# A change to a kernel

A Trainium2 kernel in Tile. Each change is traced through the code before it is run; then its result is given, and at the end why.

## The inputs

From the reference program:

~~~python
D_MODEL = 1024
BATCH = 1
SEQ = 1024
DEPTH = 1
RWKV_HEAD_DIM = 64
RWKV_DIM = D_MODEL // 2
RWKV_HEADS = RWKV_DIM // RWKV_HEAD_DIM
DECAY_LORA = 64
AAA_LORA = 64
GN_EPS = 64e-5
NSA_HEAD_DIM = 64
NSA_DIM = D_MODEL // 2
NSA_Q_HEADS = NSA_DIM // NSA_HEAD_DIM
NSA_KV_GROUPS = 2
NSA_GROUP_SIZE = NSA_Q_HEADS // NSA_KV_GROUPS
NSA_KV_DIM = NSA_KV_GROUPS * NSA_HEAD_DIM
CMP_BLOCK = 32
CMP_STRIDE = 16
CMP_HIDDEN = 256
SEL_BLOCK = 64
N_SELECT = 16
WINDOW = 512
Q_BLOCK = 128
ROPE_THETA = 500000.0
ROPE_DIM = NSA_HEAD_DIM // 4
MEM_LEN = 256
X_HEADS = 4
X_HEAD_DIM = D_MODEL // X_HEADS
D_FF = 2816
CONV_WIDTH = 3
LN_EPS = 1e-5
ALPHA = (2 * DEPTH) ** 0.25
BETA = (8 * DEPTH) ** -0.25
NEG = -1e30
BIG = 1e30
RWKV_COLS = 3 * RWKV_DIM + DECAY_LORA + AAA_LORA
NSA_COLS = NSA_DIM + 6 * NSA_KV_DIM + 3 * NSA_Q_HEADS
GATE_COLS = 2 * D_MODEL
N_IN = RWKV_COLS + NSA_COLS + GATE_COLS
kernel_name = 'hybrid_rwkv7_nsa_deepnorm_layer'
_first_inputs = setup_inputs
~~~

The reference program's inputs, by name, type and shape:

~~~text
x: float32 [1, 1024, 1024]
mem: float32 [1, 256, 1024]
w_in: float32 [1, 1024, 5016]
rwkv_mu: float32 [1, 1664]
rwkv_w0: float32 [1, 512]
rwkv_w2: float32 [1, 64, 512]
rwkv_a0: float32 [1, 512]
rwkv_a2: float32 [1, 64, 512]
rwkv_k_k: float32 [1, 512]
rwkv_k_a: float32 [1, 512]
rwkv_r_k: float32 [1, 8, 64]
rwkv_gn_g: float32 [1, 512]
rwkv_gn_b: float32 [1, 512]
nsa_pe_k: float32 [1, 32, 64]
nsa_pe_v: float32 [1, 32, 64]
nsa_ck_w1: float32 [1, 2048, 256]
nsa_ck_w2: float32 [1, 256, 64]
nsa_cv_w1: float32 [1, 2048, 256]
nsa_cv_w2: float32 [1, 256, 64]
merge_p_a: float32 [1, 512, 1024]
merge_p_b: float32 [1, 512, 1024]
mix_w_o: float32 [1, 1024, 1024]
ln1_g: float32 [1, 1024]
ln1_b: float32 [1, 1024]
xa_wq: float32 [1, 1024, 1024]
xa_wk: float32 [1, 1024, 1024]
xa_wv: float32 [1, 1024, 1024]
xa_wo: float32 [1, 1024, 1024]
ln2_g: float32 [1, 1024]
ln2_b: float32 [1, 1024]
ffn_w_up: float32 [1, 1024, 5632]
ffn_conv_w: float32 [1, 3, 5632]
ffn_conv_b: float32 [1, 5632]
ffn_w_down: float32 [1, 2816, 1024]
ln3_g: float32 [1, 1024]
ln3_b: float32 [1, 1024]
~~~

## The kernel

This version passes the check below. Parts that the changes do not touch are left out, as marked.

~~~python
import math
from contextlib import ExitStack
import numpy as np
import concourse.bass as bass
import concourse.tile as tile
from concourse import mybir
from concourse._compat import with_exitstack
F32 = mybir.dt.float32
F32R = mybir.dt.float32r
AF = mybir.ActivationFunctionType
OP = mybir.AluOpType
AX = mybir.AxisListType
PSUM = bass.MemoryType.PSUM
DRAM = bass.MemoryType.DRAM
P = 128
D = 1024
T = 1024
NT = T // P
HALF = 512
RC = 512
NSA0 = 3 * RC + 128
NSA_COLS = 512 + 6 * 128 + 24
GATE0 = NSA0 + NSA_COLS
FF = 2816
NF = FF // P
CH = 64
NC8 = HALF // CH
MEM = 256
ALPHA = 2.0 ** 0.25
LN_EPS = 1e-5
GN_EPS = 64e-5
DEC = math.exp(-0.5)
NEG = -1e30
X_SCALE = 256.0 ** -0.5
WUNIT = 1024
BRANCHES = (1, 2, 0)
AHEAD = 3
PB = 4
PSPLIT = "ggv"
FILL = (1, 0.9, 0.95, 0.95, 0.95, 0.95, 0.95, 0.95)
FILL0 = 0
PLAN = "mmmmmmmm" "aaaa" "a" "aaaammmm" "mmmmaaaa" "aaaa" "aa" "mmmmaama" "mmaa" "a" "maaammmm" + "aaaam" * 5
LAG = 3
GT = 8
XQ = 3
LC, LS = (2, 2)
GATES1 = (1, 1, 1, 1, 1, 1, 2, 4)
C_ONES = 0
C_GM = 128
C_M16 = 256
C_SCAN = 320
C_COS = C_SCAN + HALF
C_SIN = C_COS + P
C_CAU = C_SIN + P
C_TAIL = C_CAU + P
C_CMP = C_TAIL + P
C_CAUT = C_CMP + T
C_TAILT = C_CAUT + P
C_ANY = C_TAILT + P
C_HOT = C_ANY + 1
C_ID = C_HOT + 3
C_N = C_ID + P
# ... lines 63 to 81 left out
    half = 8
# ... lines 83 to 90 left out
def bc(ap, n):
    return ap[:, None, :].to_broadcast([ap.shape[0], n, ap.shape[1]])
class Act:
    def __init__(self, new, name, nk=8):
        self.h, self.l = [], []
        for a in range(2):
            self.h.append([new([P, 4, HALF], F32R, f"{name}h{a}{b}") for b in range(nk // 4)])
            self.l.append([new([P, 4, HALF], F32R, f"{name}l{a}{b}") for b in range(nk // 4)])
    def mov(self, k, half):
        return self.h[half][k // 4][:, k % 4, :], self.l[half][k // 4][:, k % 4, :]
    def sta(self, k, tt):
        half, q = divmod(tt, 4)
        s = slice(q * P, q * P + P)
        return self.h[half][k // 4][:, k % 4, s], self.l[half][k // 4][:, k % 4, s]
@with_exitstack
def layer_kernel(ctx: ExitStack, tc, I, out, cst):
    nc = tc.nc
    const = ctx.enter_context(tc.tile_pool(name="const", bufs=1))
    sm = ctx.enter_context(tc.tile_pool(name="sm", bufs=4))
    drp = ctx.enter_context(tc.tile_pool(name="drp", bufs=1, space=DRAM))
    cur = {}
    turn = {}
    def opened(name, side="left"):
        st = ExitStack()
        ctx.callback(st.close)
        return st, st.enter_context(tc.tile_pool(name=name, bufs=1, side=side, reuse_waits="tile"))
    def banks(name, **roles):
        if "psum" in cur:
            cur["psum"][0].close()
        st = ExitStack()
        ctx.callback(st.close)
        cur["psum"] = st, st.enter_context(tc.tile_pool(name=name, bufs=1, space=PSUM, reuse_waits="tile"))
        cur["banks"] = roles
    def stt(shape, dt=F32, name="st"):
        return cur["st"].tile(shape, dt, tag="st", name=name, bufs=cur["nst"])
    def b8(shape, dt=F32, name="b8"):
        if "plan" in cur:
            p, n = cur[next(cur["plan"])]
            return p.tile(shape, dt, tag="a8", name=name, bufs=n)
        return cur["b8"].tile(shape, dt, tag="a8", name=name, bufs=cur["n8"])
    def in_turn(key, xs):
        turn[key] = turn.get(key, -1) + 1
        return xs[turn[key] % len(xs)]
    def bank(role, name):
        b = in_turn(role, cur["banks"][role])
        return cur["psum"][1].tile([P, HALF], F32, tag=f"b{b}", name=name, bufs=1)
    def pg(name="pg"):
        return bank("g", name)
    def pss(name="pss"):
        return bank("s", name)
    def pst(name="pst"):
        return bank("t", name)
    def pso(name="pso"):
        return bank("o", name)
    V, S, G, PE, SP = nc.vector, nc.scalar, nc.gpsimd, nc.tensor, nc.sync
    ident = const.tile([P, P], F32, name="ident")
    SP.dma_start(ident, cst[:, C_ID:C_ID + P])
    _, wa = opened("wa", "right")
# ... lines 149 to 152 left out
    epsln = const.tile([P, 1], F32, name="epsln")
    V.memset(epsln, LN_EPS)
    epsgn = const.tile([P, 1], F32, name="epsgn")
    V.memset(epsgn, GN_EPS)
    def mm3(o, lh, ll, rh, rl, start, stop):
        PE.matmul(o, lh, rh, start=start, stop=False)
        PE.matmul(o, lh, rl, start=False, stop=False)
        PE.matmul(o, ll, rh, start=False, stop=stop)
    def split(src, h, l):
        S.activation(h, src, AF.Copy)
        V.tensor_sub(l, src, h.bitcast(F32))
    class W:
        def __init__(self, ku):
            self.ku, self.h, self.l = ku, [], []
        def at(self, k, c, m):
            u, q = divmod(k, self.ku)
            return self.h[u][:, q, c:c + m], self.l[u][:, q, c:c + m]
    def wload(pieces, kt=8):
        n = sum(p.shape[1] for p in pieces)
        w = W(min(kt, WUNIT // n))
        for k0 in range(0, kt, w.ku):
            ku = min(w.ku, kt - k0)
            wp = in_turn("w", cur["w"])
            raw = wp.tile([P, ku, n], F32, tag="raw", bufs=1, name="raw")
            h = wp.tile([P, ku, n], F32R, tag="wh", bufs=2, name="wh")
            l = wp.tile([P, ku, n], F32R, tag="wl", bufs=2, name="wl")
            o = 0
            for p in pieces:
                m = p.shape[1]
                SP.dma_start(raw[:, :, o:o + m], p[k0 * P:(k0 + ku) * P].rearrange("(k p) n -> p k n", p=P))
                o += m
            split(raw, h, l)
            w.h.append(h)
            w.l.append(l)
        return w
    def gemmT(o, w, cc, act, half, m=P, nk=8):
        for k in range(nk):
            mm3(o, *w.at(k, cc, m), *act.mov(k, half), k == 0, k == nk - 1)
    def gemmN(o, act, tt, w, cc, n, nk=8):
        for k in range(nk):
            mm3(o, *act.sta(k, tt), *w.at(k, cc, n), k == 0, k == nk - 1)
    def to_T(src, tt, act):
        half, q = divmod(tt, 4)
        for kh in range(2):
            pt = pst("toT").rearrange("p (k t) -> p k t", t=P)
            for k in range(4):
                PE.transpose(pt[:, k, :], src[:, (kh * 4 + k) * P:(kh * 4 + k + 1) * P], ident)
            sl = slice(q * P, q * P + P)
            split(pt, act.h[half][kh][:, :, sl], act.l[half][kh][:, :, sl])
    win = I["w_in"][0]
    x = I["x"][0]
    xT = Act(lambda sh, dt, n: xp.tile(sh, dt, name=n), "xT")
    xts = []
    def x_load(n):
        for _ in range(n):
            tt = len(xts)
            xt = p0.tile([P, D], F32, tag="xt", name="xt", bufs=6)
            SP.dma_start(xt, x[tt * P:(tt + 1) * P, :])
            xts.append(xt)
# ... lines 212 to 214 left out
    NV = 13 + 28 + 44 + 132 + 32
    pv = const.tile([P, NV], F32, name="pv")
# ... lines 217 to 222 left out
    for gi, grp in enumerate(groups):
        n = sum(r for _, r in grp)
        rows = p0.tile([P, P], F32, name=f"rows{gi}")
# ... lines 226 to 240 left out
    def pc(name, i):
        return pv[:, col[name] + i:col[name] + i + 1]
    ya = drp.tile([RC, T], F32, name="ya")
    yb = drp.tile([512, T], F32, name="yb")
    gscr = drp.tile([2048, T], F32, name="gscr")
    rawn = drp.tile([T, NSA_COLS], F32, name="rawn")
    cso = p0.tile([P, 2 * P], F32, name="cso")
    SP.dma_start(cso, cst[:, C_COS:C_CAU])
    def nsa_proj(cc, n, scale, nh, w=None, ahead=lambda tt: None):
        w = w or wload([win[:, NSA0 + cc:NSA0 + cc + n]])
        for tt in range(NT):
# ... lines 252 to 259 left out
            a = p0.tile([P, nh, 16], F32, name="rpa", tag="rpa", bufs=2)
            b = p0.tile([P, nh, 16], F32, name="rpb", tag="rpb", bufs=2)
# ... lines 262 to 266 left out
    rows_h = [slice(0, 64), slice(64, 128)]
    KHc = [const.tile([P, 64], F32R, name=f"KHc{g}") for g in range(2)]
    KLc = const.tile([67, 2, 64], F32R, name="KLc")
    VC = const.tile([P, 2, 130], F32R, name="VC")
# ... lines 271 to 274 left out
    def windows(cc, pe):
        blk = b8([P, 16, 2, 63], name="blk")
        for g in range(2):
            ev = p0.tile([P, 4, 2, 64], F32, name="ev", tag="ev", bufs=2)
# ... lines 279 to 291 left out
    def compress(bh, bl, w1, w2, is_k):
        ps = pg("cm")
# ... lines 294 to 299 left out
        w2s = sm.tile([P, 2, 64], F32, name="w2s", tag="w2s", bufs=1)
        SP.dma_start(w2s, I[w2][0].rearrange("(j p) d -> p j d", p=P))
        ps = pst("hT").rearrange("p (j i) -> p j i", i=256)
# ... lines 303 to 322 left out
    kscr = drp.tile([D, MEM], F32, name="kscr")
    vscr = drp.tile([MEM, D], F32, name="vscr")
    memh = p0.tile([P, 8, MEM], F32R, name="memh")
    meml = p0.tile([P, 8, MEM], F32R, name="meml")
    def mem_T():
        for mt in range(2):
            m = p0.tile([P, D], F32, tag="xt", name="mem", bufs=6)
            SP.dma_start(m, I["mem"][0][mt * P:(mt + 1) * P, :])
            for kh in range(2):
                pt = pst("mT").rearrange("p (k t) -> p k t", t=P)
                for k in range(4):
                    PE.transpose(pt[:, k, :], m[:, (kh * 4 + k) * P:(kh * 4 + k + 1) * P], ident)
                ms = slice(mt * P, mt * P + P)
                split(pt, memh[:, kh * 4:kh * 4 + 4, ms], meml[:, kh * 4:kh * 4 + 4, ms])
    def mem_k(j):
        w = wload([I["xa_wk"][0][:, j * 256:(j + 1) * 256]])
        for q in range(2):
            ps = pg("mk")
            for k in range(8):
                mm3(ps[:, :MEM], *w.at(k, q * P, P), memh[:, k], meml[:, k], k == 0, k == 7)
            t = stt([P, MEM], name="mks")
            S.activation(t, ps[:, :MEM], AF.Copy)
            SP.dma_start(kscr[j * 256 + q * P:j * 256 + q * P + P, :], t)
    def mem_v(j):
        w = wload([I["xa_wv"][0][:, j * 256:(j + 1) * 256]])
        for mt in range(2):
            ms = slice(mt * P, mt * P + P)
            ps = pg("mv")
            for k in range(8):
                mm3(ps[:, :256], memh[:, k, ms], meml[:, k, ms], *w.at(k, 0, 256), k == 0, k == 7)
            t = stt([P, 256], name="mvs")
            S.activation(t, ps[:, :256], AF.Copy)
            SP.dma_start(vscr[ms, j * 256:(j + 1) * 256], t)
# ... lines 356 to 360 left out
    om = const.tile([P, 17], F32, name="om")
# ... lines 362 to 365 left out
    hbias = const.tile([P, 8], F32, name="hbias")
# ... lines 367 to 386 left out
    def gate_parts():
        while gq:
            j = gq.pop(0)
            w = wload([win[:, GATE0 + j * P:GATE0 + (j + 1) * P]])
            for half in range(2):
# ... lines 392 to 396 left out
                t = cur["st"].tile([P, HALF], F32, tag="gst", name="gst", bufs=1)
# ... lines 398 to 400 left out
    gates = gate_parts()
    def gate_chunk(n=16):
        for _ in range(n):
            next(gates, None)
    scope0.close()
    r_scope, rp = opened("rp")
    cur.update(st=rp, w=[wa])
    banks("ps1", g=[0, 1], s=[2, 3, 6], b=[4], c=[5], o=[7])
    csr = rp.tile([P, C_COS], F32, name="csr")
    SP.dma_start(csr, cst[:, 0:C_COS])
    ones = csr[:, C_ONES:C_ONES + P]
    gmask = csr[:, C_GM:C_GM + P]
    lw = rp.tile([P, RC], F32, name="lw")
    SP.dma_start(lw[0:64, :], I["rwkv_w2"][0])
    SP.dma_start(lw[64:128, :], I["rwkv_a2"][0])
    def e2(name):
        return rp.tile([P, HALF], F32, tag="e", name=name, bufs=9)
    def ex(name):
        return rp.tile([P, HALF], F32, tag="ex", name=name, bufs=6)
    def et(name):
        return rp.tile([P, HALF], F32, tag="et", name=name, bufs=2)
    def ey(name):
        return rp.tile([P, HALF], F32, tag="ey", name=name, bufs=2)
    def ew(name):
        return rp.tile([P, HALF], F32, tag="ew", name=name, bufs=2)
    def ec(name):
        return rp.tile([P, HALF], F32, tag="ec", name=name, bufs=2)
    def k4(name, dt=F32):
        return rp.tile([P, NC8, 2, CH], dt, tag="k4", name=name, bufs=8)
    def k8(name):
        return rp.tile([P, NC8, 2, 2, CH], F32, tag="k8", name=name, bufs=2)
    def kd(name):
        return rp.tile([P, NC8, 2, CH], F32, tag="kd", name=name, bufs=2)
    LO = rp.tile([P, T], F32, name="LO")
    def shifted(ps, dst, idx, half, last):
        S.activation(dst, ps, AF.Identity, scale=om[:, idx:idx + 1])
        V.scalar_tensor_tensor(dst[:, 1:HALF], ps[:, 0:HALF - 1], pc("rwkv_mu", idx), dst[:, 1:HALF], op0=OP.mult, op1=OP.add)
        if half == 0:
            V.tensor_copy(last, ps[:, HALF - 1:HALF])
        else:
            V.scalar_tensor_tensor(dst[:, 0:1], last, pc("rwkv_mu", idx), dst[:, 0:1], op0=OP.mult, op1=OP.add)
    def project(w, cc, idx, dsts):
        last = sm.tile([P, 1], F32, name="last", tag="last", bufs=4)
        for half in range(2):
            ps = pg("prj")
            gemmT(ps, w, cc, xT, half)
            shifted(ps, dsts[half], idx, half, last)
    def inv_norm(sq, bank_, tile_, scale, eps):
        ps = bank_("vs")
        for b in range(4):
            PE.matmul(ps[:, 2 * b:2 * b + 2], sq[:, b * P:(b + 1) * P], ones[:, 0:P:64], start=True, stop=True)
        rs = sm.tile([P, 8], F32, name="rs", tag="rs", bufs=2)
        if eps is None:
            V.tensor_scalar(rs, ps[:, 0:8], scale, 1e-24, op0=OP.mult, op1=OP.max)
            S.activation(rs, rs, AF.Sqrt)
        else:
            S.activation(rs, ps[:, 0:8], AF.Sqrt, scale=scale, bias=eps)
        V.reciprocal(rs, rs)
        w = tile_("w")
        S.activation(w.rearrange("p (a d) -> p a d", d=64), rs[:, :, None].to_broadcast([P, 8, 64]), AF.Copy)
        ps = bank_("bc")
        for b in range(4):
            PE.transpose(ps[:, b * P:(b + 1) * P], w[:, b * P:(b + 1) * P], ident)
        return ps
    zvs = {}
    def rwkv_half(hp, half, X):
        Xr, Xk, Xv = X
        AG, CU, ET, E2, E3 = (e2(n) for n in ("AG", "CU", "ET", "E2", "E3"))
        lo = LO[:, half * HALF:(half + 1) * HALF]
        cs_ = slice(hp * P, hp * P + P)
        ps = pss("pw")
# ... lines 472 to 474 left out
        S.activation(E3, ps, AF.Tanh, scale=0.5, bias=hbias[:, hp:hp + 1])
        G.tensor_scalar(E3, E3, 0.5, 0.5, op0=OP.mult, op1=OP.add)
        S.activation(AG, ps2, AF.Tanh, scale=0.5, bias=hbias[:, 4 + hp:5 + hp])
        G.tensor_scalar(AG, AG, 0.5, 0.5, op0=OP.mult, op1=OP.add)
        r8 = lambda a: a.rearrange("p (c t) -> p c t", t=CH)
        V.tensor_tensor_scan(CU, csr[:, C_SCAN:C_SCAN + HALF], E3, 0.0, op0=OP.mult, op1=OP.add)
        S.activation(ET, CU, AF.Exp, scale=-DEC)
        S.activation(E2, CU, AF.Exp, scale=DEC)
        G.tensor_tensor(E3, CU, E3, op=OP.subtract)
        S.activation(E3, E3, AF.Exp, scale=-DEC)
        TMP, KKN = e2("TMP"), e2("KKN")
        S.activation(TMP, Xk, AF.Square, scale=pc("rwkv_k_k", hp))
        ps = inv_norm(TMP, pss, ew, 64.0, None)
        V.scalar_tensor_tensor(KKN, Xk, pc("rwkv_k_k", hp), ps, op0=OP.mult, op1=OP.mult)
        KP, BH, KH = e2("KP"), e2("BH"), e2("KH")
        S.activation(KP, AG, AF.Identity, scale=pc("rwkv_k_a", hp), bias=om[:, 13 + hp:14 + hp])
        G.tensor_tensor(KP, KP, Xk, op=OP.mult)
        V.tensor_tensor(BH, KKN, AG, op=OP.mult)
        V.tensor_tensor(BH, BH, E2, op=OP.mult)
        V.tensor_tensor(KH, KP, E2, op=OP.mult)
        WC = sm.tile([P, NC8, 1], F32, name="WC", tag="WC", bufs=3)
        G.tensor_copy(WC, r8(ET)[:, :, CH - 1:CH])
        BB, KB_ = e2("BB"), e2("KB")
        wc = r8(ET)[:, :, CH - 1:CH].to_broadcast([P, NC8, CH])
        G.tensor_tensor(r8(BB), r8(BH), wc, op=OP.mult)
        G.tensor_tensor(r8(KB_), r8(KH), wc, op=OP.mult)
        TMP, BV = e2("TMP2"), ec("BV")
        V.scalar_tensor_tensor(TMP, Xr, pc("rwkv_r_k", hp), KP, op0=OP.mult, op1=OP.mult)
        ps = pss("pbo")
        PE.matmul(ps, ones, TMP, start=True, stop=True)
        V.scalar_tensor_tensor(BV, ps, 64.0, Xv, op0=OP.mult, op1=OP.mult)
        AMR = k8("AMR")
        for h, rw in enumerate(rows_h):
            V.scalar_tensor_tensor(AMR[rw, :, 0, h, :], r8(KKN[rw]), -1.0, r8(E3[rw]), op0=OP.mult, op1=OP.mult)
            V.tensor_tensor(AMR[rw, :, 1, h, :], r8(Xr[rw]), r8(ET[rw]), op=OP.mult)
        GB, KS, SV, ZV = k4("GB"), k4("KS"), k4("SV"), k4("ZV")
        zvs[hp, half] = ZV
        if half == 0:
            for h, rw in enumerate(rows_h):
                G.memset(ZV[rw, 0, h, :], 0.0)
        for j in range(2):
            ps = pss("gb").rearrange("p (c a t) -> p c a t", a=2, t=CH)
            for ci in range(4):
                c = 4 * j + ci
# ... lines 519 to 526 left out
            for h in range(2):
                rx = rows_h[1 - h]
                m = gmask[rx].rearrange("p (a t) -> p a t", a=2)[:, None].to_broadcast([64, 4, 2, CH])
                V.tensor_tensor(AMR[rx, 4 * j:4 * j + 4, :, h, :], ps[rx], m, op=OP.mult)
        for src, flip, dsts in ((BB, 0, (KS,)), (KB_, 1, (KS,)), (Xv, 1, (ZV, SV))):
            ps = pss("tr").rearrange("p (c n) -> p c n", n=P)
            for c in range(4):
                PE.transpose(ps[:, c, :], src[:, c * P:(c + 1) * P], ident)
            if src is Xv:
                mv = sm.tile([P, 4, 2], F32, name="vm", tag="vm", bufs=2)
                V.tensor_reduce(mv, ps.rearrange("p c (h d) -> p c h d", h=2), axis=AX.X, op=OP.add)
            for q, rq in enumerate(rows_h):
                for h in range(2):
                    ro = rows_h[1 - h] if flip else rows_h[h]
                    for dst in dsts:
                        o, i = dst[ro, q:NC8:2, h, :], ps[rq, :, h * 64:h * 64 + 64]
                        if src is Xv:
                            m = mv[rq, :, h][:, :, None].to_broadcast([64, 4, 64])
                            V.scalar_tensor_tensor(o, m, -1.0 / 64, i, op0=OP.mult, op1=OP.add)
                        else:
                            S.activation(o, i, AF.Copy)
        LT = GB[:, :, 0, :]
        d1 = drp.tile([8, NC8, 16, 16], F32, name="d1", tag="d1", bufs=2)
        d2 = drp.tile([2, 8, NC8, 16, 16], F32, name="d2", tag="d2", bufs=2)
# ... lines 551 to 554 left out
        LB = rp.tile([64, 16, 16], F32, name="LB", tag="LB", bufs=1)
        SP.dma_start(LB, d1.rearrange("a c s t -> (a c) s t"))
        DB = rp.tile([64, 2, 16, 16], F32, name="DB", tag="DB", bufs=1)
        G.memset(DB[:, 0], 0.0)
        G.memset(DB[:, 0].rearrange("p a b -> p (a b)")[:, 0:256:17], 1.0)
        tmp = rp.tile([64, 240], F32, name="stmp", tag="stmp", bufs=1)
# ... lines 561 to 566 left out
        UU, DD, EE = r8(et("UU")), r8(et("DD")), kd("EE")
        QQ = UU
        G.memset(DD, 0.0)
        G.memset(EE, 0.0)
        for hb in range(8):
            r0 = (hb // 4) * 64 + (hb % 4) * 16
            cc = (hb % 4) * 16
            for w in range(2):
                SP.dma_start((DD, EE[:, :, hb // 4, :])[w][r0:r0 + 16, :, cc:cc + 16], d2[w, hb].rearrange("c s t -> s c t"))
        G.tensor_tensor(UU, LT, bc(csr[:, C_M16:C_M16 + 64], NC8), op=OP.mult)
        yield
        ps = bank("b", "q1").rearrange("p (c d) -> p c d", d=CH)
        for c in range(NC8):
            for rw in rows_h:
                PE.matmul(ps[rw, c, :], UU[rw, c], DD[rw, c], start=True, stop=True)
        S.activation(QQ, ps, AF.Copy)
        ps = bank("b", "d1").rearrange("p (c d) -> p c d", d=CH)
        for c in range(NC8):
            for h in range(2):
                a = slice(h * 64, h * 64 + 32)
                PE.matmul(ps[a, c, 0:32], EE[a, c, h, 0:32], QQ[a, c, 0:32], start=True, stop=True)
        for h in range(2):
            a = slice(h * 64, h * 64 + 32)
            V.tensor_tensor(DD[a, :, 0:32], DD[a, :, 0:32], ps[a, :, 0:32], op=OP.add)
        ps = bank("b", "e1").rearrange("p (c d) -> p c d", d=CH)
        for c in range(NC8):
            for h, rw in enumerate(rows_h):
                PE.matmul(ps[rw, c, :], QQ[rw, c], EE[rw, c, h], start=True, stop=True)
        for h, rw in enumerate(rows_h):
            V.tensor_tensor(EE[rw, :, h], EE[rw, :, h], ps[rw], op=OP.add)
        ps = bank("b", "q2").rearrange("p (c d) -> p c d", d=CH)
        for c in range(NC8):
            for h in range(2):
                a, b = slice(h * 64, h * 64 + 32), slice(h * 64 + 32, h * 64 + 64)
                PE.matmul(ps[b, c, 0:32], LT[a, c, 32:64], DD[a, c, 0:32], start=True, stop=True)
        for h in range(2):
            b = slice(h * 64 + 32, h * 64 + 64)
            S.activation(QQ[b, :, 0:32], ps[b, :, 0:32], AF.Copy)
        ps = bank("b", "e2").rearrange("p (c d) -> p c d", d=CH)
        for c in range(NC8):
            for h in range(2):
                a, b = slice(h * 64, h * 64 + 32), slice(h * 64 + 32, h * 64 + 64)
                PE.matmul(ps[a, c, 0:32], QQ[b, c, 0:32], EE[b, c, h, 32:64], start=True, stop=True)
        for h in range(2):
            a = slice(h * 64, h * 64 + 32)
            V.tensor_copy(EE[a, :, h, 32:64], ps[a, :, 0:32])
        yield
        nxt = zvs.get((hp, half + 1))
        pair = lambda t: t.rearrange("p h d -> p (h d)")
        for c in range(NC8):
            ps = bank("c", "x")
            PE.matmul(ps[:, 0:P], pair(AMR[:, c, 0]), pair(ZV[:, c]), start=True, stop=True)
            XS = sm.tile([P, P], F32, name="XS", tag="XS", bufs=2)
            V.tensor_copy(XS, ps[:, 0:P])
            ps = bank("c", "sa")
            PE.matmul(ps[:, 0:P], pair(EE[:, c]), XS, start=True, stop=True)
            V.tensor_copy(SV[0:64, c, 0, :], ps[0:64, 0:64])
            S.activation(SV[64:128, c, 1, :], ps[64:128, 64:128], AF.Copy)
            if not (half == 1 and c == NC8 - 1):
                ps = bank("c", "z")
                PE.matmul(ps[:, 0:P], pair(KS[:, c]), pair(SV[:, c]), start=True, stop=True)
                for h, rw in enumerate(rows_h):
                    dst = ZV[rw, c + 1, h, :] if c < NC8 - 1 else nxt[rw, 0, h, :]
                    V.scalar_tensor_tensor(dst, ZV[rw, c, h, :], WC[rw, c, :], ps[rw, h * 64:h * 64 + 64], op0=OP.mult, op1=OP.add)
        psy = pso("psy")
        for c in range(NC8):
# ... lines 633 to 637 left out
        Y = ey("Y")
        S.activation(Y, psy, AF.Copy)
        Y2 = ey("Y2")
        S.activation(Y2, Y, AF.Square)
        ps = inv_norm(Y2, pso, ew, 1.0, epsgn)
        V.tensor_tensor(Y, Y, ps, op=OP.mult)
        S.activation(Y, Y, AF.Identity, scale=pc("rwkv_gn_g", hp), bias=pc("rwkv_gn_b", hp))
        G.tensor_tensor(Y, Y, BV, op=OP.add)
        SP.dma_start(ya[hp * P:(hp + 1) * P, half * HALF:(half + 1) * HALF], Y)
    def wc_(a, n=P):
        return win[:, a:a + n]
    def piece(a):
        return wload([wc_(a)]), 0
    project(*piece(3 * RC), 12, [LO[:, 0:HALF], LO[:, HALF:T]])
    S.activation(LO[0:64, :], LO[0:64, :], AF.Tanh)
    Xs, its = {}, {}
    def pre(i):
        hp, half = divmod(i, 2)
        if half == 0:
            Xs[hp] = [[ex(f"X{a}{j}") for j in range(3)] for a in range(2)]
            for j in range(3):
                project(*piece(j * RC + hp * P), j * 4 + hp, [Xs[hp][a][j] for a in range(2)])
        its[i] = rwkv_half(hp, half, Xs[hp][half])
        next(its[i])
    pre(0)
    pre(1)
    next(its[0])
    for i in range(8):
        with tc.high_priority(offset=100000):
            next(its[i], None)
            if i < 7:
                next(its[i + 1])
        if i < 6:
            pre(i + 2)
        for _ in range(GATES1[i]):
            gate_chunk()
# ... lines 674 to 677 left out
    mkr = npl.tile([P, C_ANY - C_CAU], F32R, name="mkr")
    idr = npl.tile([P, P], F32R, name="idr")
    V.tensor_copy(idr, ident)
    flags = npl.tile([P, 4], F32, name="flags")
# ... lines 682 to 685 left out
    KL = npl.tile([67, 2, 2, T], F32R, name="KL")
    for br, cc in enumerate((768, 1024)):
        kl_ = b8([P, NT, P], name="kld")
        G.dma_start(kl_, rawn[:, cc:cc + P].rearrange("(a p) c -> p a c", p=P))
        KHt = npl.tile([P, 2, T], F32R, name=f"KHt{br}")
# ... lines 691 to 703 left out
        VV = npl.tile([P, NT, 2, 129], F32R, name=f"VV{br}")
# ... lines 705 to 712 left out
    def queries(qb):
        qr = stt([P, 4, 2, 64], name="qr")
        src = rawn[qb * P:(qb + 1) * P, 0:512].rearrange("t (g r d) -> g t r d", g=2, r=4)
        for g in range(2):
            SP.dma_start(qr[:, :, g, :], src[g])
        gr = sm.tile([P, 8, 3], F32, name="gr", tag="gr", bufs=3)
        SP.dma_start(gr, rawn[qb * P:(qb + 1) * P, 1280:1304].rearrange("t (h c) -> t h c", c=3))
        S.activation(gr, gr, AF.Exp, scale=-1.0)
        V.tensor_scalar(gr, gr, 1.0, None, op0=OP.add)
# ... lines 722 to 724 left out
        ps = pst("qT").rearrange("p (r t) -> p r t", t=P)
        for r in range(4):
            PE.transpose(ps[:, r, :], qr[:, r].rearrange("p g d -> p (g d)"), ident)
        Q = npl.tile([P, 8, P], F32R, tag="q", bufs=2, name="Q")
        Q2 = b8([67, 2, 4, P], F32R, name="Q2")
        for g, rw in enumerate(rows_h):
# ... lines 731 to 735 left out
    def span(qb, br):
        lo = max(0, qb - 4) if br == 2 else 0
        return lo, 1 if br == 0 else qb + 1 - lo
    nms = [npl.tile([P, 4, 67], F32R, name=f"nm{i}") for i in range(2)]
    for t_ in nms:
        V.memset(t_.bitcast(F32), 0.0)
    def maxima(qb, g, Q, Q2):
        pad = in_turn("nm", nms)
        nm = pad[:, :, 64:67]
        for br in (1, 2, 0):
# ... lines 746 to 749 left out
            if nk > HALF:
                part = sm.tile([P, 2, 4], F32, name="part", tag="part", bufs=3)
# ... lines 752 to 777 left out
        ps = pst("row")
# ... lines 779 to 782 left out
    def weights(qb, g, br, kb, Q, Q2):
# ... lines 784 to 797 left out
        hl = npl.tile([P, 4, P], F32R, tag="ph", bufs=PB, name="ph")
        h = hl[:kw]
        l = npl.tile([P, 4, P], F32R, tag="pl", bufs=PB, name="pl") if br else hl[64:128]
        e = npl.tile([P, 4, P], F32, tag="pe", bufs=3, name="pe")[:kw]
# ... lines 802 to 808 left out
    LTURN = [G.tensor_tensor if c == "g" else V.tensor_tensor for c in PSPLIT]
    def values(qb, g, br, kb, h, l, po, gr, O):
# ... lines 811 to 813 left out
        due = [f for n, f in late if n <= 0]
# ... lines 815 to 826 left out
        t = npl.tile([65, HALF], F32, name="po1", tag="po1", bufs=2)
# ... lines 828 to 830 left out
    def combined(qb, g, br, t, gr, O):
        ps = pst("poT")[:, 0:260].rearrange("p (r n) -> p r n", n=65)
        for r in range(4):
            PE.transpose(ps[:, r, :], t[:, r * P:(r + 1) * P], ident[0:65, 0:65])
        rs = sm.tile([P, 4], F32, name="prs", tag="prs", bufs=4)
# ... lines 836 to 838 left out
        first = br == BRANCHES[0]
        o = d if first else npl.tile([P, 4, 64], F32, name="po2", tag="po2", bufs=2)
# ... lines 841 to 845 left out
    def stored(qb, O):
        ps = pst("oT")
        for k in range(4):
            PE.transpose(ps[:, k * P:(k + 1) * P], O[:, 2 * k:2 * k + 2, :].rearrange("p h d -> p (h d)"), ident)
        t = stt([P, 4, P], name="o1")
        S.activation(t, ps.rearrange("p (k t) -> p k t", t=P), AF.Copy)
        cur["upper"] = qb <= 4
        S.dma_start(yb[:, qb * P:(qb + 1) * P].rearrange("(k p) t -> p k t", p=P), t)
    macc = []
    def y_load(src, half, y, new):
        for k in range(4):
            t = new([P, HALF], name="yld")
            SP.dma_start(t, src[k * P:(k + 1) * P, half * HALF:(half + 1) * HALF])
            split(t, y.h[half][0][:, k], y.l[half][0][:, k])
    def y_act(yp):
        return Act(lambda sh, dt, n: yp.tile(sh, dt, tag=n, bufs=1, name=n), "y", nk=4)
    def gate_load(i, k, half, new):
        gt = new([P, HALF], name="gl")
        (S if i else SP).dma_start(gt, gscr[i * D + k * P:i * D + (k + 1) * P, half * HALF:(half + 1) * HALF])
        return gt
    def fillers():
# ... lines 867 to 870 left out
        ml = lambda sh, name: npl.tile(sh, F32, tag="ml", bufs=2, name=name)
        y = y_act(yp)
        macc.extend([yp.tile([P, 4, HALF], F32, name=f"macc{a}{b}") for b in range(2)] for a in range(2))
        for half in range(2):
# ... lines 875 to 914 left out
    def fill(n):
        owed[0] += n
        while owed[0] >= 1:
            next(more, None)
            owed[0] -= 1
    qs = {NT - 1: queries(NT - 1)}
    outs = {}
    def blocks(qb, g):
        if g == 0:
            outs[qb] = npl.tile([P, 8, 64], F32, tag="O", bufs=2, name="O")
        Q, Q2, gr = qs[qb]
        for br in BRANCHES:
            po = pso("po")
            for kb in range(span(qb, br)[1]):
                pend.append((qb, g, br, kb, *weights(qb, g, br, kb, Q, Q2), po, gr, outs[qb]))
                if len(pend) > AHEAD:
                    values(*pend.pop(0))
                yield
    pend = []
    items = [(qb, g) for qb in reversed(range(NT)) for g in range(2)]
    for _ in maxima(NT - 1, 0, *qs[NT - 1][:2]):
# ... lines 936 to 940 left out
        gen = iter(()) if nq is None else maxima(nq, ng, *qs[nq][:2])
        nb = sum(span(qb, br)[1] for br in BRANCHES)
        did = 0
        for z, _ in enumerate(blocks(qb, g)):
# ... lines 945 to 948 left out
        for _ in gen:
# ... lines 950 to 955 left out
    ml = lambda sh, name: npl.tile(sh, F32, tag="ph", bufs=PB, name=name)
# ... lines 957 to 967 left out
    _, mp = opened("mp")
    _, wb = opened("wb")
    _, sp = opened("sp")
# ... lines 971 to 976 left out
    def merged(half, k, m):
        mh, ml = mT.h[half][k // 4][:, k % 4, :], mT.l[half][k // 4][:, k % 4, :]
        S.activation(mh, m, AF.Copy, scale=0.5)
        V.scalar_tensor_tensor(ml, m, 0.5, mh.bitcast(F32), op0=OP.mult, op1=OP.subtract)
# ... lines 981 to 984 left out
        ps = pg("mg")
        gemmT(ps, w[j], (k % 2) * P, y, 0, nk=4)
        V.scalar_tensor_tensor(g, g, 1.0, ps, op0=OP.add, op1=OP.mult)
# ... lines 988 to 990 left out
    _, ap_ = opened("ap")
    cur["a"] = ap_, 9
    def layer_norm(acc, gname, bname, dst):
# ... lines 994 to 996 left out
        def rows(tt):
            r = acc[tt // 2][:, tt % 2, :]
            bs = sm.tile([P, 2, 6], F32, name="bs", tag="bs", bufs=2)
            mv = sm.tile([P, 3], F32, name="mv", tag="mv", bufs=2)
# ... lines 1001 to 1013 left out
        return rows
    def residual(src, order):
        acc = [b8([P, 2, D], name="acc") for _ in range(4)]
        for i in order:
            SP.dma_start(acc[i], src[i * 256:(i + 1) * 256, :].rearrange("(a p) d -> p a d", p=P))
        return acc
    def out_proj(a, wname, res, gname, bname, dst=None, order=range(NT)):
        acc = residual(res, [tt // 2 for tt in order[::2]])
        norm = layer_norm(acc, gname, bname, dst)
        nT = Act(b8, "nT")
        def add(w, j, tt):
            ps = pg("op")
            gemmN(ps[:, :256], a, tt, w, 0, 256)
            v = acc[tt // 2][:, tt % 2, j * 256:(j + 1) * 256]
            V.scalar_tensor_tensor(v, v, ALPHA, ps[:, :256], op0=OP.mult, op1=OP.add)
# ... lines 1029 to 1044 left out
    x1 = drp.tile([T, D], F32, name="x1")
    x1T, _ = out_proj(mT, "mix_w_o", x, "ln1_g", "ln1_b", x1, order=(4, 5, 6, 7, 0, 1, 2, 3))
    qh = [b8([P, 2, T], F32R, f"xqh{h}") for h in range(4)]
    ql = [b8([P, 2, T], F32R, f"xql{h}") for h in range(4)]
    def x_query(h):
        w = wload([I["xa_wq"][0][:, h * 256:(h + 1) * 256]])
        for half in range(2):
            for q in range(2):
                ps = pg("xq")
                gemmT(ps, w, q * P, x1T, half)
                hs = slice(half * HALF, (half + 1) * HALF)
                split(ps, qh[h][:, q, hs], ql[h][:, q, hs])
    def x_front(h, half):
        ps = []
        for q2 in range(2):
# ... lines 1060 to 1064 left out
            nm = sm.tile([P, 4], F32, name="xnm", tag="xnm", bufs=3)
# ... lines 1066 to 1074 left out
    def x_back(h, half, ps):
        PT = []
# ... lines 1077 to 1106 left out
        for half in range(2):
# ... lines 1108 to 1115 left out
    wup, wdn = I["ffn_w_up"][0], I["ffn_w_down"][0]
    def conv(ps, half, ci, last):
        c = stt([P, HALF], name="cv")
        S.activation(c, ps, AF.Identity, scale=pc("cw2", ci), bias=pc("ffn_conv_b", ci))
        for s, nme in ((1, "cw1"), (2, "cw0")):
            V.scalar_tensor_tensor(c[:, s:], ps[:, :HALF - s], pc(nme, ci), c[:, s:], op0=OP.mult, op1=OP.add)
            if half:
                V.scalar_tensor_tensor(c[:, 0:s], last[:, 2 - s:2], pc(nme, ci), c[:, 0:s], op0=OP.mult, op1=OP.add)
        if not half:
            V.tensor_copy(last, ps[:, HALF - 2:HALF])
        return c
    f = 0
    for n in (2, 4, 4, 4, 4, 4):
        done = f + n == NF
# ... lines 1130 to 1132 left out
        for i in range(n):
            w = wload([wup[:, (f + i) * P:(f + i + 1) * P], wup[:, FF + (f + i) * P:FF + (f + i + 1) * P]])
            gt = b8([P, 2, T], F32R, "gT")
            last = [sm.tile([P, 2], F32, name="cl", tag="cl", bufs=6) for _ in range(2)]
# ... lines 1137 to 1147 left out
        def add(w, j, tt):
            ps = pg("dn")
            ts_ = slice(tt * P, tt * P + P)
            for k in range(n):
                mm3(ps, gts[k][:, 0, ts_], gts[k][:, 1, ts_], *w.at(k, 0, HALF), k == 0, k == n - 1)
            v = acc[tt // 2][:, tt % 2, j * HALF:(j + 1) * HALF]
            V.scalar_tensor_tensor(v, v, 1.0 if f else ALPHA, ps, op0=OP.mult, op1=OP.add)
# ... lines 1155 to 1167 left out
_INS = ['x', 'mem', 'w_in', 'rwkv_mu', 'rwkv_w0', 'rwkv_w2', 'rwkv_a0', 'rwkv_a2', 'rwkv_k_k', 'rwkv_k_a',
# ... lines 1169 to 1171 left out
def kernel(**inputs):
# ... lines 1173 to 1176 left out
    for name in _INS:
        a = np.ascontiguousarray(inputs[name])
        arrays[f"in_{name}_dram"] = a
        aps[name] = nc.dram_tensor(f"in_{name}_dram", a.shape, mybir.dt.from_np(a.dtype), kind="ExternalInput").ap()
    arrays["in_const_dram"] = shape_constants()
    cst = nc.dram_tensor("in_const_dram", (P, C_N), F32, kind="ExternalInput").ap()
    out = nc.dram_tensor("out_0_dram", (1, T, D), F32, kind="ExternalOutput").ap()
# ... lines 1184 to 1188 left out
~~~

## The check

Each version is built for the chip and then run in the instruction-level simulator with its race detector on. The run must end, and the outputs must be finite and agree with the reference within bounds. A version can fail by a data race, a semaphore race, a deadlock, NaN or inf, wrong values, a read of memory that it has not written, or a refusal by the build. The simulator fills memory that was never written with NaN and refuses most reads of bytes that still belong to an earlier tile. Tile gives a tile its slot at its first write; tiles of one tag take their slots in the order in which the code first writes them, while other ready work may be reordered; a deadlock over slots is found when the kernel is built.

## Change 1, to the kernel above

~~~diff
--- before.py
+++ after.py
@@ -43,6 +43,8 @@
 LAG = 3
 GT = 8
 XQ = 3
+L_DENSE = 0.69
+L_SUBST = 28
 LC, LS = (2, 2)
 GATES1 = (1, 1, 1, 1, 1, 1, 2, 4)
 C_ONES = 0
@@ -443,9 +445,12 @@
         last = sm.tile([P, 1], F32, name="last", tag="last", bufs=4)
         for half in range(2):
             ps = pg("prj")
-            gemmT(ps, w, cc, xT, half)
-            shifted(ps, dsts[half], idx, half, last)
-    def inv_norm(sq, bank_, tile_, scale, eps):
+            for k in range(8):
+                mm3(ps, *w.at(k, cc, P), *xT.mov(k, half), k == 0, k == 7)
+                if k == 7:
+                    shifted(ps, dsts[half], idx, half, last)
+                yield L_DENSE, 0
+    def norm_sums(sq, bank_, tile_, scale, eps):
         ps = bank_("vs")
         for b in range(4):
             PE.matmul(ps[:, 2 * b:2 * b + 2], sq[:, b * P:(b + 1) * P], ones[:, 0:P:64], start=True, stop=True)
@@ -458,13 +463,19 @@
         V.reciprocal(rs, rs)
         w = tile_("w")
         S.activation(w.rearrange("p (a d) -> p a d", d=64), rs[:, :, None].to_broadcast([P, 8, 64]), AF.Copy)
+        return w
+    def norm_back(w, bank_):
         ps = bank_("bc")
         for b in range(4):
             PE.transpose(ps[:, b * P:(b + 1) * P], w[:, b * P:(b + 1) * P], ident)
         return ps
     zvs = {}
-    def rwkv_half(hp, half, X):
-        Xr, Xk, Xv = X
+    r8 = lambda a: a.rearrange("p (c t) -> p c t", t=CH)
+    pair = lambda t: t.rearrange("p h d -> p (h d)")
+    class Half:
+        pass
+    def operands(i):
+        u, (hp, half) = units[i], divmod(i, 2)
         AG, CU, ET, E2, E3 = (e2(n) for n in ("AG", "CU", "ET", "E2", "E3"))
         lo = LO[:, half * HALF:(half + 1) * HALF]
         cs_ = slice(hp * P, hp * P + P)
@@ -476,15 +487,20 @@
         G.tensor_scalar(E3, E3, 0.5, 0.5, op0=OP.mult, op1=OP.add)
         S.activation(AG, ps2, AF.Tanh, scale=0.5, bias=hbias[:, 4 + hp:5 + hp])
         G.tensor_scalar(AG, AG, 0.5, 0.5, op0=OP.mult, op1=OP.add)
-        r8 = lambda a: a.rearrange("p (c t) -> p c t", t=CH)
         V.tensor_tensor_scan(CU, csr[:, C_SCAN:C_SCAN + HALF], E3, 0.0, op0=OP.mult, op1=OP.add)
         S.activation(ET, CU, AF.Exp, scale=-DEC)
         S.activation(E2, CU, AF.Exp, scale=DEC)
         G.tensor_tensor(E3, CU, E3, op=OP.subtract)
         S.activation(E3, E3, AF.Exp, scale=-DEC)
+        yield 1.3, 0.5
+        while not have(projections, hp):
+            yield 0, 0.5
+        Xr, Xk, Xv = Xs[hp][half]
         TMP, KKN = e2("TMP"), e2("KKN")
         S.activation(TMP, Xk, AF.Square, scale=pc("rwkv_k_k", hp))
-        ps = inv_norm(TMP, pss, ew, 64.0, None)
+        w = norm_sums(TMP, pss, ew, 64.0, None)
+        yield 1.0, 4.5
+        ps = norm_back(w, pss)
         V.scalar_tensor_tensor(KKN, Xk, pc("rwkv_k_k", hp), ps, op0=OP.mult, op1=OP.mult)
         KP, BH, KH = e2("KP"), e2("BH"), e2("KH")
         S.activation(KP, AG, AF.Identity, scale=pc("rwkv_k_a", hp), bias=om[:, 13 + hp:14 + hp])
@@ -498,20 +514,23 @@
         wc = r8(ET)[:, :, CH - 1:CH].to_broadcast([P, NC8, CH])
         G.tensor_tensor(r8(BB), r8(BH), wc, op=OP.mult)
         G.tensor_tensor(r8(KB_), r8(KH), wc, op=OP.mult)
-        TMP, BV = e2("TMP2"), ec("BV")
+        TMP = e2("TMP2")
         V.scalar_tensor_tensor(TMP, Xr, pc("rwkv_r_k", hp), KP, op0=OP.mult, op1=OP.mult)
-        ps = pss("pbo")
-        PE.matmul(ps, ones, TMP, start=True, stop=True)
-        V.scalar_tensor_tensor(BV, ps, 64.0, Xv, op0=OP.mult, op1=OP.mult)
+        u.X, u.KKN, u.E3, u.ET, u.BH, u.KH, u.BB, u.KB, u.TMP, u.WC = (Xr, Xk, Xv), KKN, E3, ET, BH, KH, BB, KB_, TMP, WC
+        yield 0.5, 6.0
+    def couplings(me):
+        u, (hp, half) = units[me], divmod(me, 2)
+        (Xr, Xk, Xv), KKN, E3, ET, BH, KH, BB, KB_, TMP = u.X, u.KKN, u.E3, u.ET, u.BH, u.KH, u.BB, u.KB, u.TMP
         AMR = k8("AMR")
         for h, rw in enumerate(rows_h):
             V.scalar_tensor_tensor(AMR[rw, :, 0, h, :], r8(KKN[rw]), -1.0, r8(E3[rw]), op0=OP.mult, op1=OP.mult)
             V.tensor_tensor(AMR[rw, :, 1, h, :], r8(Xr[rw]), r8(ET[rw]), op=OP.mult)
         GB, KS, SV, ZV = k4("GB"), k4("KS"), k4("SV"), k4("ZV")
-        zvs[hp, half] = ZV
+        u.AMR, u.GB, u.KS, u.SV, u.ZV = AMR, GB, KS, SV, ZV
         if half == 0:
             for h, rw in enumerate(rows_h):
                 G.memset(ZV[rw, 0, h, :], 0.0)
+        yield 0, 5.0
         for j in range(2):
             ps = pss("gb").rearrange("p (c a t) -> p c a t", a=2, t=CH)
             for ci in range(4):
@@ -528,23 +547,7 @@
                 rx = rows_h[1 - h]
                 m = gmask[rx].rearrange("p (a t) -> p a t", a=2)[:, None].to_broadcast([64, 4, 2, CH])
                 V.tensor_tensor(AMR[rx, 4 * j:4 * j + 4, :, h, :], ps[rx], m, op=OP.mult)
-        for src, flip, dsts in ((BB, 0, (KS,)), (KB_, 1, (KS,)), (Xv, 1, (ZV, SV))):
-            ps = pss("tr").rearrange("p (c n) -> p c n", n=P)
-            for c in range(4):
-                PE.transpose(ps[:, c, :], src[:, c * P:(c + 1) * P], ident)
-            if src is Xv:
-                mv = sm.tile([P, 4, 2], F32, name="vm", tag="vm", bufs=2)
-                V.tensor_reduce(mv, ps.rearrange("p c (h d) -> p c h d", h=2), axis=AX.X, op=OP.add)
-            for q, rq in enumerate(rows_h):
-                for h in range(2):
-                    ro = rows_h[1 - h] if flip else rows_h[h]
-                    for dst in dsts:
-                        o, i = dst[ro, q:NC8:2, h, :], ps[rq, :, h * 64:h * 64 + 64]
-                        if src is Xv:
-                            m = mv[rq, :, h][:, :, None].to_broadcast([64, 4, 64])
-                            V.scalar_tensor_tensor(o, m, -1.0 / 64, i, op0=OP.mult, op1=OP.add)
-                        else:
-                            S.activation(o, i, AF.Copy)
+            yield 1.6, 1.0
         LT = GB[:, :, 0, :]
         d1 = drp.tile([8, NC8, 16, 16], F32, name="d1", tag="d1", bufs=2)
         d2 = drp.tile([2, 8, NC8, 16, 16], F32, name="d2", tag="d2", bufs=2)
@@ -565,7 +568,6 @@
         G.tensor_copy(DB[:, 1], DB[:, 0].rearrange("p a b -> p b a"))
         SP.dma_start(d2.rearrange("w a c s t -> (a c) w (s t)"), DB.rearrange("p w s t -> p w (s t)"))
         UU, DD, EE = r8(et("UU")), r8(et("DD")), kd("EE")
-        QQ = UU
         G.memset(DD, 0.0)
         G.memset(EE, 0.0)
         for hb in range(8):
@@ -574,12 +576,43 @@
             for w in range(2):
                 SP.dma_start((DD, EE[:, :, hb // 4, :])[w][r0:r0 + 16, :, cc:cc + 16], d2[w, hb].rearrange("c s t -> s c t"))
         G.tensor_tensor(UU, LT, bc(csr[:, C_M16:C_M16 + 64], NC8), op=OP.mult)
-        yield
+        u.UU, u.DD, u.EE, u.clock = UU, DD, EE, clock[0] + L_SUBST
+        for src, flip, dsts in ((BB, 0, (KS,)), (KB_, 1, (KS,)), (Xv, 1, (ZV, SV))):
+            ps = pss("tr").rearrange("p (c n) -> p c n", n=P)
+            for c in range(4):
+                PE.transpose(ps[:, c, :], src[:, c * P:(c + 1) * P], ident)
+            if src is Xv:
+                mv = sm.tile([P, 4, 2], F32, name="vm", tag="vm", bufs=2)
+                V.tensor_reduce(mv, ps.rearrange("p c (h d) -> p c h d", h=2), axis=AX.X, op=OP.add)
+            for q, rq in enumerate(rows_h):
+                for h in range(2):
+                    ro = rows_h[1 - h] if flip else rows_h[h]
+                    for dst in dsts:
+                        o, v = dst[ro, q:NC8:2, h, :], ps[rq, :, h * 64:h * 64 + 64]
+                        if src is Xv:
+                            m = mv[rq, :, h][:, :, None].to_broadcast([64, 4, 64])
+                            V.scalar_tensor_tensor(o, m, -1.0 / 64, v, op0=OP.mult, op1=OP.add)
+                        else:
+                            S.activation(o, v, AF.Copy)
+            yield 0.5, 0.8
+        if me >= 2:
+            while not outputs_[me - 2].done:
+                yield 0, 0.5
+        u.BV = ec("BV")
+        ps = pss("pbo")
+        PE.matmul(ps, ones, TMP, start=True, stop=True)
+        V.scalar_tensor_tensor(u.BV, ps, 64.0, Xv, op0=OP.mult, op1=OP.mult)
+        yield 1.1, 0
+    def inverse(i):
+        u = units[i]
+        UU, DD, EE, LT = u.UU, u.DD, u.EE, u.GB[:, :, 0, :]
+        QQ = UU
         ps = bank("b", "q1").rearrange("p (c d) -> p c d", d=CH)
         for c in range(NC8):
             for rw in rows_h:
                 PE.matmul(ps[rw, c, :], UU[rw, c], DD[rw, c], start=True, stop=True)
         S.activation(QQ, ps, AF.Copy)
+        yield 0.8, 1.2
         ps = bank("b", "d1").rearrange("p (c d) -> p c d", d=CH)
         for c in range(NC8):
             for h in range(2):
@@ -588,12 +621,13 @@
         for h in range(2):
             a = slice(h * 64, h * 64 + 32)
             V.tensor_tensor(DD[a, :, 0:32], DD[a, :, 0:32], ps[a, :, 0:32], op=OP.add)
-        ps = bank("b", "e1").rearrange("p (c d) -> p c d", d=CH)
+        ps = pss("e1").rearrange("p (c d) -> p c d", d=CH)
         for c in range(NC8):
             for h, rw in enumerate(rows_h):
                 PE.matmul(ps[rw, c, :], QQ[rw, c], EE[rw, c, h], start=True, stop=True)
         for h, rw in enumerate(rows_h):
             V.tensor_tensor(EE[rw, :, h], EE[rw, :, h], ps[rw], op=OP.add)
+        yield 1.0, 1.5
         ps = bank("b", "q2").rearrange("p (c d) -> p c d", d=CH)
         for c in range(NC8):
             for h in range(2):
@@ -602,6 +636,7 @@
         for h in range(2):
             b = slice(h * 64 + 32, h * 64 + 64)
             S.activation(QQ[b, :, 0:32], ps[b, :, 0:32], AF.Copy)
+        yield 0.5, 1.0
         ps = bank("b", "e2").rearrange("p (c d) -> p c d", d=CH)
         for c in range(NC8):
             for h in range(2):
@@ -610,24 +645,33 @@
         for h in range(2):
             a = slice(h * 64, h * 64 + 32)
             V.tensor_copy(EE[a, :, h, 32:64], ps[a, :, 0:32])
-        yield
-        nxt = zvs.get((hp, half + 1))
-        pair = lambda t: t.rearrange("p h d -> p (h d)")
+        yield 0.5, 1.2
+    def recurrence(i):
+        u, (hp, half) = units[i], divmod(i, 2)
+        AMR, EE, KS, SV, ZV, WC = u.AMR, u.EE, u.KS, u.SV, u.ZV, u.WC
         for c in range(NC8):
             ps = bank("c", "x")
             PE.matmul(ps[:, 0:P], pair(AMR[:, c, 0]), pair(ZV[:, c]), start=True, stop=True)
             XS = sm.tile([P, P], F32, name="XS", tag="XS", bufs=2)
             V.tensor_copy(XS, ps[:, 0:P])
+            yield 0.3, 1.2
             ps = bank("c", "sa")
             PE.matmul(ps[:, 0:P], pair(EE[:, c]), XS, start=True, stop=True)
             V.tensor_copy(SV[0:64, c, 0, :], ps[0:64, 0:64])
             S.activation(SV[64:128, c, 1, :], ps[64:128, 64:128], AF.Copy)
+            yield 0.3, 1.4
             if not (half == 1 and c == NC8 - 1):
                 ps = bank("c", "z")
                 PE.matmul(ps[:, 0:P], pair(KS[:, c]), pair(SV[:, c]), start=True, stop=True)
+                while c == NC8 - 1 and not couplings_[i + 1].done:
+                    yield 0, 0.5
                 for h, rw in enumerate(rows_h):
-                    dst = ZV[rw, c + 1, h, :] if c < NC8 - 1 else nxt[rw, 0, h, :]
+                    dst = ZV[rw, c + 1, h, :] if c < NC8 - 1 else units[i + 1].ZV[rw, 0, h, :]
                     V.scalar_tensor_tensor(dst, ZV[rw, c, h, :], WC[rw, c, :], ps[rw, h * 64:h * 64 + 64], op0=OP.mult, op1=OP.add)
+                yield 0.3, 1.8
+    def outputs(i):
+        u, (hp, half) = units[i], divmod(i, 2)
+        AMR, GB, SV, ZV = u.AMR, u.GB, u.SV, u.ZV
         psy = pso("psy")
         for c in range(NC8):
             for h, rw in enumerate(rows_h):
@@ -635,42 +679,72 @@
         for c in range(NC8):
             for h, rw in enumerate(rows_h):
                 PE.matmul(psy[rw, c * CH:(c + 1) * CH], SV[rw, c, h, :], GB[rw, c, 1, :], start=False, stop=c == NC8 - 1)
+        u.out = True
         Y = ey("Y")
         S.activation(Y, psy, AF.Copy)
         Y2 = ey("Y2")
         S.activation(Y2, Y, AF.Square)
-        ps = inv_norm(Y2, pso, ew, 1.0, epsgn)
+        yield 2.8, 2.5
+        w = norm_sums(Y2, pso, ew, 1.0, epsgn)
+        yield 1.0, 4.0
+        ps = norm_back(w, pso)
         V.tensor_tensor(Y, Y, ps, op=OP.mult)
         S.activation(Y, Y, AF.Identity, scale=pc("rwkv_gn_g", hp), bias=pc("rwkv_gn_b", hp))
-        G.tensor_tensor(Y, Y, BV, op=OP.add)
+        G.tensor_tensor(Y, Y, u.BV, op=OP.add)
         SP.dma_start(ya[hp * P:(hp + 1) * P, half * HALF:(half + 1) * HALF], Y)
+        yield 0.5, 0
     def wc_(a, n=P):
         return win[:, a:a + n]
     def piece(a):
         return wload([wc_(a)]), 0
-    project(*piece(3 * RC), 12, [LO[:, 0:HALF], LO[:, HALF:T]])
-    S.activation(LO[0:64, :], LO[0:64, :], AF.Tanh)
-    Xs, its = {}, {}
-    def pre(i):
-        hp, half = divmod(i, 2)
-        if half == 0:
-            Xs[hp] = [[ex(f"X{a}{j}") for j in range(3)] for a in range(2)]
-            for j in range(3):
-                project(*piece(j * RC + hp * P), j * 4 + hp, [Xs[hp][a][j] for a in range(2)])
-        its[i] = rwkv_half(hp, half, Xs[hp][half])
-        next(its[i])
-    pre(0)
-    pre(1)
-    next(its[0])
-    for i in range(8):
-        with tc.high_priority(offset=100000):
-            next(its[i], None)
-            if i < 7:
-                next(its[i + 1])
-        if i < 6:
-            pre(i + 2)
-        for _ in range(GATES1[i]):
-            gate_chunk()
+    clock = [0.0]
+    units = [Half() for _ in range(8)]
+    Xs = {}
+    class Task:
+        def __init__(self, gen, may=lambda: True, urgent=False):
+            self.gen, self.may, self.urgent, self.started, self.done, self.due = gen, may, urgent, False, False, 0.0
+        def ready(self):
+            if not self.started:
+                self.started = self.may()
+                self.due = max(self.due, clock[0])
+            return self.started and self.due <= clock[0]
+        def step(self):
+            with tc.high_priority(offset=100000) if self.urgent else ExitStack():
+                r = next(self.gen, None)
+            if r is None:
+                self.done = True
+            else:
+                clock[0] += r[0]
+                self.due = clock[0] + r[1]
+    have = lambda tasks, i: tasks[i].done
+    def decays():
+        yield from project(*piece(3 * RC), 12, [LO[:, 0:HALF], LO[:, HALF:T]])
+        S.activation(LO[0:64, :], LO[0:64, :], AF.Tanh)
+    def projected(hp):
+        Xs[hp] = [[ex(f"X{a}{j}") for j in range(3)] for a in range(2)]
+        for j in (1, 0, 2):
+            yield from project(*piece(j * RC + hp * P), j * 4 + hp, [Xs[hp][a][j] for a in range(2)])
+    def gates_timed():
+        for _ in gates:
+            yield L_DENSE, 0
+    first = Task(decays())
+    projections = [Task(projected(hp), (lambda hp=hp: first.done if hp == 0 else couplings_[2 * hp - 1].done)) for hp in range(4)]
+    operands_ = [Task(operands(i), (lambda i=i: first.done if i == 0 else couplings_[i - 1].done)) for i in range(8)]
+    couplings_ = [Task(couplings(i), (lambda i=i: operands_[i].done and (i < 1 or inverses[i - 1].done) and (i < 2 or hasattr(units[i - 2], "out")))) for i in range(8)]
+    inverses = [Task(inverse(i), (lambda i=i: couplings_[i].done and clock[0] >= units[i].clock), True) for i in range(8)]
+    recurrences = [Task(recurrence(i), (lambda i=i: inverses[i].done), True) for i in range(8)]
+    outputs_ = [Task(outputs(i), (lambda i=i: recurrences[i].done)) for i in range(8)]
+    wide = Task(gates_timed())
+    classes = (recurrences, outputs_, inverses, couplings_, operands_, [first], projections, [wide])
+    with tc.manual_schedule(engines={mybir.EngineType.PE}):
+        while not all(t.done for t in outputs_):
+            for tasks in classes:
+                t = next((t for t in tasks if not t.done), None)
+                if t is not None and t.ready():
+                    t.step()
+                    break
+            else:
+                clock[0] += 0.25
     r_scope.close()
     n_scope, npl = opened("npl")
     cur.update(st=npl, nst=2, b8=npl, n8=2, w=[wa])
~~~

### Trace

1. Hunks in order.
   - New constants `L_DENSE`, `L_SUBST`.
   - `project` becomes a generator: one `mm3` per yield, with its PSUM tile `pg("prj")` (banks 0, 1) open over 8 steps.
   - `inv_norm` splits into `norm_sums` and `norm_back`; the `ew` tile (2 slots) lives across a yield.
   - `rwkv_half` splits into `operands` (tags `e`, `ew`, `WC`), `couplings` (`k8`, `k4`, `et`, `kd`, `ec`, `d1`, `d2`, banks 2, 3, 6), `inverse` (bank 4, with `e1` moved to the `s` banks), `recurrence` (bank 5, `XS`) and `outputs` (bank 7, `ey`, `ew`).
   - The driver becomes `Task` objects chosen by class priority on a modelled clock, inside `manual_schedule` for PE. `gate_chunk` calls become the task `wide`.

2. Tag `e`, 9 slots. A unit creates AG, CU, ET, E2, E3, TMP, KKN, KP, BH, KH, BB, KB, TMP2: 13 tiles. CU and TMP are dead before KH, AG after BH, E2 after KH. At TMP2 the live set is ET, E3, KKN, KP, BH, KH, BB, KB, TMP2, exactly 9. Unit i+1 starts under `couplings_[i - 1].done` in its own indexing, by which time `pbo`, the last reader of TMP, has been issued. The count holds.

3. Tags `k4` (8) and `k8` (2). Four `k4` tiles per unit leave room for two units. Couplings 2 require `hasattr(units[i - 2], "out")`, set after the `psy` matmuls, the last readers of AMR, GB, SV and ZV of unit 0. Units 4 and 7 meet the same gate on units 2 and 5. No read is left behind a reused slot.

4. `kd`, `et`, `WC`, `ec`. EE of unit i is last read in recurrence i, before `out`. UU and DD are last read in inverse i, and couplings i+1 wait for `inverses[i - 1].done`. WC has 3 slots: operands 3 need couplings 2 done, hence unit 0 out, hence recurrence 0 done. BV of unit me waits for `outputs_[me - 2].done`, after the add that reads the old BV was issued.

5. `ex`, 6 slots. Projections of hp=1 start at `couplings_[1].done`. Xv is last read in the `tr` and `pbo` parts of couplings 1, and Xr and Xk earlier. All 6 tiles of hp=0 have their readers issued.

6. The state hand-over: could `units[i + 1].ZV` be missing? At c=7 of an even unit, `while c == NC8 - 1 and not couplings_[i + 1].done` yields first. Couplings i+1 need inverse i and the output of unit i-1, neither of which waits on recurrence i. The python loop has no cycle there. Bank 5 stays held, but only `recurrence` uses it, and only one such task is active.

7. The `s` banks. `pw`, `vs`, `bc`, `gb`, `tr`, `pbo` and `e1` each issue their writers and readers inside one step, with no yield between. A later tile on banks 2, 3 or 6 always finds its predecessor's readers earlier in the order. `ew`: one tile outstanding from `operands` and one from `outputs` make 2. The matmul `start` flags stay one group each, as before.

8. The `g` banks differ: here a tile is open over yields. Who uses them at once? In `project`, `ps = pg("prj")` is followed by eight `yield L_DENSE, 0`, and the last reader is `shifted` at k=7. The other user is `wide`, running `gate_parts`, whose body is partly left out. The printed parts show a weight load per j and a loop over two halves, and the old driver took 16 `next` calls per chunk. With a modelled cost of `L_DENSE` per yield, that fits 2 halves times 8 k steps, so its accumulation tile would also be open over yields. The exact bank call is not printed.

9. Could the two meet in one bank? `bank` uses `in_turn("g", [0, 1])`, a shared counter blind to which tile is still open. `[first]` and `projections` stand ahead of `[wide]`, and a projection's delay is 0, so once started it is ready at every pick and `wide` never runs until it ends. Trip at the start: `first` and then `projections[0]` run in full before `wide` takes its first step, so they never overlap.

10. Middle trip, hp=1. While couplings 1 wait for inverse 0 (at least the 28 of `L_SUBST`) and other delays, `wide` runs in the gaps, one k step at a time. Suppose turn t gave it bank 1 and it has issued k=0..3 when `couplings_[1].done` becomes true. `projections[1]` starts: half 0 takes turn t+1, bank 0, and finishes with `shifted`. Half 1 takes turn t+2, bank 1, where the gate tile still lacks k=4..7 and its reader. Tag `b1` has `bufs=1`. The first write of `prj` needs the gate tile released, and that release needs gate matmuls appearing later in code.

11. Can PE take those gate matmuls earlier? The new `with tc.manual_schedule(engines={mybir.EngineType.PE})` reads as keeping PE in written order, and the projection's matmuls stand ahead of the gates' k=4..7. The Trainium skill (PSUM and TensorE pages) also states that matmuls start and complete in program order once issued. The `prj` write waits for a release that comes behind it on the same queue: a cycle over a slot, seen at build.

12. Does the event hit a group boundary instead? No condition aligns `couplings_[1].done` with a multiple of 8 gate steps. The same meeting recurs for hp=2 at `couplings_[3].done` and hp=3 at `couplings_[5].done` if `wide` is unfinished. All three would have to land on a boundary. The gate work is long (the old driver's 12 chunks of 16 steps, near 132 on the modelled clock), so `wide` is surely unfinished at the first.

13. Weight tags `wh` and `wl`, 2 slots: `wide` keeps one set, the projection one, and the next projection piece reuses the slot its predecessor freed. The sets do not cross. Another question is whether `wide` finishes before the loop ends, since only `outputs_` are tested. The modelled idle time looks sufficient but is near, and a shortfall could leave gates unfinished at the loop's end.

14. Weighing. Slot counts for the unit tiles are guarded. The blind rotation of banks 0 and 1 with two interleaved open accumulations, under a fixed PE order, is the fault met first, at build. What remains uncertain is the unseen yield placement in `gate_parts`. The forecast is a deadlock over the PSUM slot, with unfinished gates as a distant second.

Verdict before the run: it deadlocks (chance of passing: 17 in 100).

### Result

The version deadlocked.

~~~text
DeadlockException: Deadlock detected!
Tile gr_9842 (needed by I-9843, InstDMACopy from kernel.py::793) is waiting for a slot of tag 'gr' (without tag= or offset=, a tile's tag is its name) of pool 'sm' (bufs=3); all of that tag's slots are held by gr_8118, gr_8562, gr_9256.
Tile EE_4417 (needed by I-4419, InstMemset from kernel.py::572) is waiting for a slot of tag 'kd' of pool 'rp' (bufs=2); all of that tag's slots are held by EE_3062, EE_3603.
Tile DD_4416 (needed by I-4418, InstMemset from kernel.py::571) is waiting for a slot of tag 'et' of pool 'rp' (bufs=2); all of that tag's slots are held by DD_3602, UU_3601.
Tile wh_3800 (needed by I-3803, InstActivation from kernel.py::164) is waiting for a slot of tag 'wh' (without tag= or offset=, a tile's tag is its name) of pool 'wa' (bufs=2); all of that tag's slots are held by wh_3541, wh_3713.
Tile raw_3984 (needed by I-3987, InstDMACopy from kernel.py::184) is waiting for a slot of tag 'raw' (without tag= or offset=, a tile's tag is its name) of pool 'wa' (bufs=1); all of that tag's slots are held by raw_3799.
Tile ZV_4262 (needed by I-4263, InstMemset from kernel.py::532) is waiting for a slot of tag 'k4' of pool 'rp' (bufs=8); all of that tag's slots are held by GB_2924, GB_3440, KS_2925, KS_3441, SV_2926, SV_3442, ZV_2927, ZV_3443.
Tile prj_3759 (needed by I-3760, InstMatmult from kernel.py::160) is waiting for a slot of tag 'b0' of pool 'ps1' (bufs=1); all of that tag's slots are held by gt_3546.
Tile DB_4959 (needed by I-4960, InstMemset from kernel.py::561) is waiting for a slot of tag 'DB' (without tag= or offset=, a tile's tag is its name) of pool 'rp' (bufs=1); all of that tag's slots are held by DB_4379.
If the tiles on a line above must be live at the same time, raise bufs= for their tag or give some of them another tag.
  line 1258, in kernel: with tile.TileContext(nc) as tc:
~~~

## Trying a fix

Steps 10 and 11 found it, with banks 0 and 1 exchanged: prj_3759 wants b0, which gt_3546 holds. Projections need their own bank. A gate left open at the loop's end, step 13's shortfall, would outlive ps1, so the loop must also finish wide.

~~~diff
--- before.py
+++ after.py
@@ -408,5 +408,5 @@
     r_scope, rp = opened("rp")
     cur.update(st=rp, w=[wa])
-    banks("ps1", g=[0, 1], s=[2, 3, 6], b=[4], c=[5], o=[7])
+    banks("ps1", g=[0], p=[1], s=[2, 3, 6], b=[4], c=[5], o=[7])
     csr = rp.tile([P, C_COS], F32, name="csr")
     SP.dma_start(csr, cst[:, 0:C_COS])
@@ -445,5 +445,5 @@
         last = sm.tile([P, 1], F32, name="last", tag="last", bufs=4)
         for half in range(2):
-            ps = pg("prj")
+            ps = bank("p", "prj")
             for k in range(8):
                 mm3(ps, *w.at(k, cc, P), *xT.mov(k, half), k == 0, k == 7)
@@ -738,5 +738,5 @@
     classes = (recurrences, outputs_, inverses, couplings_, operands_, [first], projections, [wide])
     with tc.manual_schedule(engines={mybir.EngineType.PE}):
-        while not all(t.done for t in outputs_):
+        while not (wide.done and all(t.done for t in outputs_)):
             for tasks in classes:
                 t = next((t for t in tasks if not t.done), None)
~~~

Bank 0 then serves gates only and bank 1 projections only, so each new tile's predecessor has its matmuls and readers earlier in the order. The wh pair suffices: a suspended gate holds one slot and projection pieces pass through the other. The kd, et, k4, raw, DB and gr waits should vanish as followers. Waiting for wide covers unfinished gates. The remaining risks are a second deadlock hidden by this one and the unprinted gate body, likely to use only role g. Chance of passing: 85 in 100.

The patched version passed the check.

The run confirms that separate banks, together with the new loop test, let the build finish and the check pass (the patched version was not run on a chip). The patch cures the fault. It gives up alternation between two banks within each stream: a new group waits for its predecessor's reader. That gates draw only role `g` rests on left-out lines. "must also finish wide" is not proven, since no run has the separate banks without the new loop test. A condition in the task loop that holds projections back while a gate group is open could mend it instead.

## Why change 1 failed

The rule is read from the code and borne out by the deadlock: with PE kept in written order by `manual_schedule`, a tile's first write, when PE makes it, must not wait for a bank whose open tile still needs PE work written later. The blind rotation in `in_turn` does not ensure this. The old driver likely did, by running `pre` and `gate_chunk()` one after the other with whole gate groups in each chunk of 16 steps; the body of `gate_parts` that would show this is left out.

On a chip. The build stops while the instructions are being ordered, so no program exists and nothing reaches a chip.

The trace in hindsight. Steps 8 to 12 decided it, step 10 with the banks as an example that "Suppose" left open. Step 4 has a slip of index: couplings i+1 wait for inverse i (the condition of couplings i is `inverses[i - 1].done`), and its conclusion on UU and DD holds only with that reading.

Steps 8 and 12 rested on the left-out body of `gate_parts`, and step 11 on a reading of `manual_schedule`. The failing run supports the open gate tile and the fixed order. The two units in the `k4` line, with a third waiting, fit the first meeting, at hp=1.

Step 13's second doubt, `wide` unfinished when the loop ends, is not settled for the failing version, which was never built to the end. The patched version removes the doubt by testing `wide.done` in the loop, so its pass does not show whether `wide` would have finished without that test.

To carry over. When a change splits PSUM accumulations into tasks interleaved step by step in a fixed PE order, check that a task which can preempt another never asks the shared bank rotation for a bank whose open tile still needs PE work written later.
